# A change to a kernel

A Trainium2 kernel in Tile. Each change is traced through the code before it is run; then its result is given, and at the end why.

## The inputs

From the reference program:

~~~python
D_MODEL = 1024
BATCH = 1
SEQ = 256
DEPTH = 2
N_MIXERS = 3
BLOCK = 128
EPS = 1e-6
NEG = -1e30
SB_HEADS = 16
SB_HEAD_DIM = 64
DIL_GROUPS = ((128, 1), (512, 4), (2048, 16))
DIL_HEADS = 8
DIL_HEAD_DIM = 64
N_BUCKETS = 32
BUCKET_MAX_DIST = 2048
MLA_HEADS = 16
MLA_Q_RANK = 384
MLA_KV_RANK = 256
MLA_NOPE = 64
MLA_ROPE = 32
MLA_V = 64
ROPE_THETA = 10000.0
D_FF = 2816
CONV_W = 3
GRID_W = 64
CTX_LEN = 256
BRANCH_W = 512
NA_HEADS = 8
NA_DH = BRANCH_W // NA_HEADS
NA_WIN_R = 8
NA_WIN_C = 16
DA_HEADS = 4
DA_DH = 64
DA_VD = 2 * DA_DH
DA_QK = DA_HEADS * 2 * DA_DH
GM_GROUPS = 4
GM_CHUNK = 128
GM_GW = BRANCH_W // GM_GROUPS
N_BRANCH = 3
N_EXPERTS = 16
EC_CAPACITY = 2
EXPERT_FF = 1024
Q_BLOCK = 128
ROPE_AXIS = DA_DH // 2
N_MOD = 6
KV_SIZES = (BRANCH_W, BRANCH_W, DA_QK, DA_HEADS * DA_VD)
Q_SIZES = (BRANCH_W, DA_QK, BRANCH_W, BRANCH_W, N_BRANCH * D_MODEL)
KV_COLS = sum(KV_SIZES)
PROJ_COLS = KV_COLS + sum(Q_SIZES)
_drawn_inputs = setup_inputs
def setup_inputs(seed=0):
    out = dict(first_inputs(seed))
    for name, value in second_inputs(seed + 1).items():
        if name != "x":
            out[name + "_2"] = value
    return out
def setup_inputs(seed=0):
    import zlib
    import numpy as np
    out = dict(_drawn_inputs(seed))
    spreads = {}
    factors = {'b_ada_2': 4.487,
     'g_norm1_2': 6.529,
     'g_norm2_2': 8.0,
     'na_rpb_2': 8.0,
     'da_lam_q1_2': 8.0,
     'da_lam_k1_2': 8.0,
     'da_lam_q2_2': 8.0,
     'da_lam_k2_2': 8.0,
     'da_subln_g_2': 8.0,
     'gm_ln_g_2': 8.0,
     'gm_ln_b_2': 8.0,
     'gm_b_s_2': 7.076}
    for name, (base, spread) in spreads.items():
        noise = np.random.default_rng([zlib.crc32(name.encode()), seed]).standard_normal(out[name].shape)
        drawn = base * np.exp(spread * noise) if base else spread * noise
        out[name] = jnp.asarray(drawn.astype(out[name].dtype))
    for name, factor in factors.items():
        out[name] = (out[name] * factor).astype(out[name].dtype)
    return out
~~~

## The kernel

This version passes the check below. Parts that the changes do not touch are left out, as marked.

~~~python
import math
from contextlib import ExitStack
import numpy as np
import concourse.bass as bass
from concourse import mybir
from concourse._compat import with_exitstack
from concourse.masks import make_identity
F32 = mybir.dt.float32
F32R = mybir.dt.float32r
U32 = mybir.dt.uint32
AF = mybir.ActivationFunctionType
ALU = mybir.AluOpType
# ... lines 13 to 16 left out
S = 256
# ... lines 18 to 30 left out
def shape_constants():
# ... lines 32 to 43 left out
    for p in range(128):
        axis, half, f = (p % 64) // 32, (p % 32) // 16, p % 16
# ... lines 46 to 59 left out
def model(ctx, tc, I, out):
    nc = tc.nc
    act, dve, pool_e, pe = nc.scalar, nc.vector, nc.gpsimd, nc.tensor
    def opool(stack, name, bufs=1, **kw):
        return stack.enter_context(tc.tile_pool(name=name, bufs=bufs, **kw))
    per = opool(ctx, "per")
    psum = opool(ctx, "psum", bufs=8, space=PSUM)
    dram = opool(ctx, "dram", space=DRAM)
    def bank(name):
        return psum.tile([128, 512], F32, name=name, tag="ps")
# ... lines 70 to 80 left out
    class Ring:
        def __init__(self, stack, name, n, nh, order=None):
            if order is None:
                self.ps = [opool(stack, name, bufs=n, reuse_waits="tile")]
            else:
                ps = [opool(stack, f"{name}_{i}", reuse_waits="tile") for i in range(n)]
# ... lines 87 to 95 left out
        def split(self, v, p=None):
            k, c = v.shape[1], v.shape[2]
            p = p or self.h
            hi = p.tile([128, 2048], F32R, name="wh", tag="wh")
            hv = hi[:, :k * c].rearrange("p (k c) -> p k c", c=c)
            act.activation(hv, v, AF.Copy)
            lo = p.tile([128, 2048], F32R, name="wl", tag="wl")
# ... lines 103 to 110 left out
    rows = per.tile([128, 128], F32, name="rows")
# ... lines 112 to 124 left out
    Amod = [[[per.tile([128, 8], F32, name=f"A{l}{s}{n}") for n in range(2)] for s in range(2)] for l in range(2)]
# ... lines 126 to 135 left out
    def prologue():
        with ExitStack() as st:
# ... lines 138 to 169 left out
            oh = tp.tile([33, 3, 384], F32, name="oh")
# ... lines 171 to 192 left out
    def run(*units):
        weave(*units)
    def weave(*lists, then=None):
        at = [0] * len(lists)
# ... lines 197 to 199 left out
        for _ in range(sum(len(x) for x in lists)):
# ... lines 201 to 214 left out
        def f():
            if "w" not in st:
                st["w"] = ring.hl(src, k, c)
# ... lines 218 to 226 left out
    def row_rstd(sp, a, b, ja, jb, both=False, rp=None):
        ss = sp.tile([128, 2], F32, name="ss", tag="ss", bufs=4)
        act.activation(ja, a, AF.Square, scale=1.0 / 32, accum_out=ss[:, 0:1])
# ... lines 230 to 237 left out
    HALVES = [[lh, rh], [lh, rh]]
    PIECES = [[lh, rh], [lh, slice(512, 768), slice(768, 1024)]]
# ... lines 240 to 256 left out
    def hl_tile(p, tag, n, w, bufs=1):
        return (p.tile([128, n, w], F32R, name=tag + "h", tag=tag + "h", bufs=bufs),
                p.tile([128, n, w], F32R, name=tag + "l", tag=tag + "l", bufs=bufs))
# ... lines 260 to 273 left out
    def norm_units(sp, x, xn, h, A=None, B=None, g=None, ny=None, alone=False):
        def turned(t, c):
            def f():
# ... lines 277 to 280 left out
                hi, lo = h[0][:, c:c + 4, ts], h[1][:, c:c + 4, ts]
                bv = b.rearrange("p (c q) -> p c q", c=4)
# ... lines 283 to 303 left out
        dve.tensor_tensor(lo, src, hi.bitcast(F32), op=ALU.subtract)
    def u_projT(ring, src, h, evac):
        st = {}
        fetch = fetcher(st, ring, src, 8, 256)
        def half(j):
            def f():
                if j == 0:
                    fetch()
                    st["b"] = bank("b")
                for k in range(8):
                    mm3(st["b"][:, j * 256:j * 256 + 256], sub(st["w"], slice(None), k, slice(j * 128, j * 128 + 128)),
                        sub(h, slice(None), k), k == 0, k == 7)
                if j == 1:
                    evac(st["b"])
# ... lines 318 to 321 left out
    def u_rows(ring, src, h, evac):
        st = {}
        fetch = fetcher(st, ring, src, 8, 256)
        def half(t):
            def f():
                if t == 0:
                    fetch()
                    st["b"] = bank("b")
                for k in range(8):
                    mm3(st["b"][:, t * 256:t * 256 + 256], sub(h, slice(None), k, slice(t * 128, t * 128 + 128)),
                        sub(st["w"], slice(None), k), k == 0, k == 7)
                if t == 1:
                    evac(st["b"])
# ... lines 335 to 338 left out
    def u_out(ring, src, kt, lhs, acc, last=2, fine=False):
        units = []
# ... lines 341 to 344 left out
        def mk(ks, ts, ns=None):
            def f():
                if not acc:
                    acc.extend([[bank("acc")[:, :c.stop - c.start] for c in (PIECES if fine else HALVES)[t]] for t in range(2)])
                for k in ks:
                    fetch(k // 2)
                for t in ts:
                    cs = (PIECES if fine else HALVES)[t]
                    for k in ks:
                        for n in range(len(cs)) if ns is None else ns:
                            mm3(acc[t][n], sub(lhs, slice(None), k, slice(t * 128, t * 128 + 128)),
                                sub(W[k // 2], slice(None), k % 2, cs[n]), k == 0, k == kt - 1)
# ... lines 357 to 363 left out
    def bcast_row(p, src, n, tag, bufs=1):
# ... lines 365 to 377 left out
        h = hl_tile(np_, "hT", 8, S)
        norm_T(np_, xr, xn, h, g=gb)
        return h, bcast_row(np_, I["norm_gains"][l, n + 1], D, "gb", 2)
    def u_mod(ring, l, g):
        st = {}
        def first():
            st["b"] = bank("b")
            mt = st["mt"] = per.tile([128, 512], F32, name="mt", tag="mt", bufs=1)
# ... lines 386 to 390 left out
        def part(k0):
            def f():
                if k0 == 0:
                    first()
                for k in range(k0, k0 + 2):
                    w = ring.load(I["w_ada_2"][l][k * 128:(k + 1) * 128, g * 2048:(g + 1) * 2048], 1, 2048)
                    for j in range(4):
                        pe.matmul(st["b"][32 * j:32 * j + 32], scT[:, k], w[:, 0, j * 512:j * 512 + 512], start=k == 0,
                                  stop=k == 7, skip_group_check=True)
            return f
        def fin():
            mt = st["mt"]
# ... lines 403 to 420 left out
    def shiftcol(l, s, n, c):
        g, j0 = (0, 0) if n == 0 else (1, 2)
        return modT[l][:, g, c % 4, j0 + c // 4, s:s + 1]
    def gate_rows(p, gb, l, n, rowmap, half=None):
# ... lines 425 to 432 left out
        def f(sel, p0):
            dve.tensor_copy(sel, ident[:, p0 + s:p0 + s + 1].to_broadcast([128, 128]))
        return f
    two = lambda b, n: b[:, :2 * n].rearrange("p (j q) -> p j q", j=2)
    def ev_copy(dst, scale=1.0):
# ... lines 438 to 441 left out
    def stick_breaking(l):
        with ExitStack() as st:
# ... lines 444 to 483 left out
                def f():
                    act.activation(LL[bt], LL[bt], AF.Ln, bias=1.0)
                    for p4 in range(4):
                        dve.scalar_tensor_tensor(LL[bt][:, p4], Z[bt][:, p4], 0.0, LL[bt][:, p4], op0=ALU.max, op1=ALU.add)
                    mask(LL[bt])
                return f
            def tr(p):
                def f():
                    z, L = Z[p // 4][:, p % 4], LL[p // 4][:, p % 4]
                    b0, b1 = bank("b"), bank("b")
                    L1 = L[:, :, 256:384]
                    pe.matmul(two(b0, 256), tri, L[:, :, 0:256], start=True, stop=False, skip_group_check=True)
                    pe.matmul(two(b0, 256)[:, :, 128:256], neg1, L1, start=False, stop=True, skip_group_check=True)
                    pe.matmul(two(b1, 128), tri, L1, start=True, stop=True)
                    dve.tensor_tensor(z[:, :, 0:256], two(b0, 256), z[:, :, 0:256], op=ALU.add)
                    dve.tensor_tensor(z[:, :, 256:384], two(b1, 128), z[:, :, 256:384], op=ALU.add)
                    act.activation(z, z, AF.Exp)
                return f
            def av(p):
                def f():
                    z = Z[p // 4][:, p % 4]
                    b = bank("b")
                    for j in range(2):
                        o = b[64 * j:64 * j + 64]
                        hc = slice((2 * p + j) * 64, (2 * p + j) * 64 + 64)
                        pe.matmul(o[:, 0:256], v[:, 0, hc], z[:, j, 0:256], start=True, stop=False, skip_group_check=True)
                        pe.matmul(o[:, 128:256], v[:, 1, hc], z[:, j, 256:384], start=False, stop=True, skip_group_check=True)
                    evac_hl(oT[0][:, p], oT[1][:, p], b[:, 0:256])
# ... lines 512 to 531 left out
    def softmax(sp, src, dst, ndim=2, scaled=True):
# ... lines 533 to 535 left out
        act.activation(dst, src, AF.Exp, bias=nm, accum_out=sm)
        rc = sp.tile([128, 1], F32, name="rc", tag="rc", bufs=8)
# ... lines 538 to 541 left out
    def dilated(l):
        with ExitStack() as st:
# ... lines 544 to 549 left out
            def qk(pp):
# ... lines 551 to 558 left out
                units = []
# ... lines 560 to 564 left out
            def ss(hd):
                pp, p2, j = hd // 4, hd // 2 % 2, hd % 2
                def f():
                    qT, kT, tb = QK[pp]
                    r = slice(64 * j, 64 * j + 64)
                    P = PP[hd] = [ap.tile([128, 3, 128], F32, name="P0", tag="P0", bufs=2),
# ... lines 571 to 584 left out
            def tt(hd):
                def f():
                    P = PP[hd]
                    pt = PT[hd] = ap.tile([128, 3, 384], F32, name="pt", tag="pt", bufs=3)
                    for g in range(3):
                        b = bank("b")
                        pe.transpose(b[:, 0:128], P[0][:, g], ident)
                        pe.transpose(b[:, 128:256], P[1][:, g, 0:128], ident)
                        pe.transpose(b[:, 256:384], P[1][:, g, 128:256], ident)
                        if g == 1:
                            dve.tensor_copy(pt[:, g], b[:, 0:384])
                        else:
                            act.activation(pt[:, g], b[:, 0:384], AF.Copy)
                return f
            def av(p):
                def f():
                    b = bank("b")
                    for g in range(3):
                        for j in range(2):
                            o = b[64 * j:64 * j + 64]
                            hc = slice((2 * p + j) * 64, (2 * p + j) * 64 + 64)
                            pt = PT[2 * p + j]
                            pe.matmul(o[:, 0:256], v[:, g, 0, hc], pt[:, g, 0:256], start=g == 0, stop=False, skip_group_check=True)
                            pe.matmul(o[:, 128:256], v[:, g, 1, hc], pt[:, g, 256:384], start=False, stop=g == 2,
                                      skip_group_check=True)
                    evac_hl(oT[0][:, p], oT[1][:, p], b[:, 0:256])
# ... lines 611 to 614 left out
            units = []
# ... lines 616 to 632 left out
    def conv_ffn(l, mid=None):
        with ExitStack() as st:
# ... lines 635 to 666 left out
            def down(chs):
                for ch in chs:
                    DN[ch][1] = ring.hl(wd[ch * 256:ch * 256 + 256], 2, 1024, hd_ if ch < nch - 1 else hv_)
                for t in range(2):
                    for ch in chs:
                        gT, wdn = DN[ch]
                        for kk in range(2):
                            k = ch * 2 + kk
                            for n in range(2):
                                mm3(acc[t][n], sub(gT, slice(None), kk, slice(t * 128, t * 128 + 128)),
                                    sub(wdn, slice(None), kk, slice(n * 512, n * 512 + 512)), k == 0, k == NF - 1)
# ... lines 678 to 690 left out
            if l == 0:
                run(um[2:])
# ... lines 693 to 699 left out
    late = opool(ctx, "late", side="right")
# ... lines 701 to 703 left out
    pool_e.iota(iota_f, pattern=[[1, 512]], base=0, channel_multiplier=0, allow_small_or_imprecise_dtypes=True)
# ... lines 705 to 710 left out
    pool_e.iota(tokid, pattern=[[128, 2]], base=0, channel_multiplier=1, allow_small_or_imprecise_dtypes=True)
    ones16 = late.tile([16, 128], F32R, name="ones16")
    dve.tensor_scalar(ones16, ident[:16, :], 0.0, 1.0, op0=ALU.mult, op1=ALU.add)
    sh = ExitStack()
    hp = opool(sh, "hp", reuse_waits="tile", side="right")
    HC = []
    def ctx_norm(sp):
        xn = [np_.tile([128, D], F32, name="xn", tag="xn", bufs=2) for _ in range(2)]
        HC.append(hT_tiles(hp))
        norm_T(sp, xc, xn, HC[0], lambda c: Amod[0][1][0][:, c:c + 1], lambda c: shiftcol(0, 1, 0, c), ny=("ny", 1))
    conv_ffn(1, ctx_norm)
    st1.close()
    X = (xr, xc)
    RT = {}
    def u_route(l, s, sp, half, whole, pieces):
        st = {"r": {}, "h2": {}, "b": {}}
        ss, ms = {}, {}
        def prep():
            A = Amod[l][s][1]
# ... lines 730 to 732 left out
            t = half()
            tv = t[:, 0:128].rearrange("p (k e) -> p k e", k=8)
            dve.tensor_tensor(tv, WR[l], B[:, :, None].to_broadcast([128, 8, 16]), op=ALU.mult)
            dve.tensor_reduce(t[:, 128:144], tv.rearrange("p k e -> p e k"), axis=AX.X, op=ALU.add)
            dve.tensor_scalar(t[:, 256:384], ident, 0.0, 1.0, op0=ALU.mult, op1=ALU.add)
# ... lines 738 to 740 left out
        def sq(t, i):
            def f():
                cs = pieces[t]
                n = len(cs)
                if i == 0:
                    ss[t] = late.tile([128, 4], F32, name="ss", tag="ssr", bufs=2)
                c = cs[i]
                act.activation(half()[:, :c.stop - c.start], X[s][:, t, c], AF.Square, scale=1.0 / 32,
                               accum_out=ss[t][:, i:i + 1])
                if n == 3 and i == 1:
                    pool_e.tensor_scalar(ss[t][:, 1:2], ss[t][:, 0:1], ss[t][:, 1:2], None, op0=ALU.add)
                if i == n - 1:
                    pool_e.tensor_scalar(ss[t][:, 3:4], ss[t][:, i - 1:i], ss[t][:, i:i + 1], EPS, op0=ALU.add, op1=ALU.add)
                    st["r"][t] = rpow(late, ss[t][:, 3:4])
            return f
        def tr(t, i, on_act):
            def f():
                c = pieces[t][i]
                b = bank("b")
                if i == 0:
                    st["h2"][t] = whole()
                for k in range(c.start // 128, c.stop // 128):
                    pe.transpose(b[:, k * 128 - c.start:k * 128 - c.start + 128], X[s][:, t, k * 128:k * 128 + 128], ident)
                dst, b = st["h2"][t][:, c], b[:, :c.stop - c.start]
                if on_act:
                    act.activation(dst, b, AF.Copy)
                else:
                    dve.tensor_copy(dst, b)
            return f
        def logits(t, i):
            def f():
                if i == 0:
                    st["b"][t] = bank("b")
                c = pieces[t][i]
                for k in range(c.start // 128, c.stop // 128):
                    pe.matmul(st["b"][t][:, 0:16], st["h2"][t][:, k * 128:k * 128 + 128], WRA[:, k], start=k == 0, stop=k == 7)
            return f
        def soft(t):
            def f():
                if t == 0:
                    st["aff"] = late.tile([128, 2, 16], F32, name="aff", tag="aff")
                aff = st["aff"][:, t]
                dve.scalar_tensor_tensor(aff, st["b"][t][:, 0:16], st["r"][t], BW, op0=ALU.mult, op1=ALU.add)
                mx = late.tile([128, 1], F32, name="mx", tag="mx", bufs=2)
                dve.tensor_reduce(mx, aff, axis=AX.X, op=ALU.max, negate=True)
                sm = late.tile([128, 1], F32, name="smx", tag="smx", bufs=2)
                act.activation(aff, aff, AF.Exp, bias=mx, accum_out=sm)
                dve.reciprocal(sm, sm)
                dve.tensor_scalar(aff, aff, sm, None, op0=ALU.mult)
            return f
        def turned(t):
            def f():
                b = bank("b")
                pe.transpose(b[0:16, 0:128], st["aff"][:, t], ident)
                if t == 0:
                    st["wk"] = per.tile([128, 512], F32, name="wk", tag="mt", bufs=1)[0:16, :].rearrange("p (i q) -> p i q", i=2)
                dve.tensor_copy(st["wk"][:, 0, t * 128:t * 128 + 128], b[0:16, 0:128])
            return f
        def topk():
            val = late.tile([16, 32], F32, name="val", tag=f"val{s}")
            ix = late.tile([16, 32], U32, name="ix", tag="ix")
            for r in range(4):
                sl = slice(8 * r, 8 * r + 8)
                wk, wn = st["wk"][:, r % 2], st["wk"][:, 1 - r % 2]
                dve.max(val[:, sl], wk)
                if r < 3:
                    dve.match_replace(wn, val[:, sl], wk, -1.0)
                dve.max_index(ix[:, sl], val[:, sl], wk)
# ... lines 809 to 815 stand in the diff
        def spread():
            ixf = RT[s][1]
            d = bd()[0:16, 0:512].rearrange("p (e c) -> p e c", c=32)
            dve.tensor_tensor(d, ixf[:, None, :].to_broadcast([16, 16, 32]), ident[:16, :16, None].to_broadcast([16, 16, 32]),
                              op=ALU.mult)
            st["b"] = bank("b")
            pe.matmul(st["b"], ones16, d.rearrange("p e c -> p (e c)"), start=True, stop=True)
        def rows(t):
            return lambda: dve.tensor_scalar(G[:, t], st["b"], tokid[:, t:t + 1], None, op0=ALU.is_equal)
# ... lines 825 to 846 stand in the diff
            kp = opool(st0, "kv")
            cm = kp.tile([128, 64], F32, name="cm")
            nc.sync.dma_start(cm, I["c_colmask"])
            rope = kp.tile([128, 2, S], F32, name="rope")
            nc.sync.dma_start(rope, I["c_rope"])
            rot = kp.tile([128, 128], F32, name="rot")
            nc.sync.dma_start(rot, I["c_rot"])
            kvc = [kp.tile([128, 4, S], F32, name="kac"), kp.tile([128, 2, 512], F32, name="vac"),
                   kp.tile([128, 4, S], F32, name="kbc"), kp.tile([128, 2, 512], F32, name="vbc")]
# ... lines 856 to 858 left out
            ap = opool(st0, "at", reuse_waits="tile")
            NS = 10
            NP = 7
            def slots(n, dt=F32):
                return [sl_.tile([128, 1024], dt, name="s4", tag="s4", bufs=NS) for _ in range(n)]
            v4 = lambda a: a.rearrange("p (k q) -> p k q", q=256)
            v2 = lambda a: a.rearrange("p (k q) -> p k q", q=512)
            def norm(s, alone=False):
                h = hT_tiles(hp)
                return h, norm_units(ap, X[s], slots(2), h, lambda c: Amod[l][s][0][:, c:c + 1], lambda c: shiftcol(l, s, 0, c),
                                     ny=("P", NP), alone=alone)
            def g_k(k, col, h, scale=1.0):
                out = []
                for i in range(2):
                    out += u_projT(ring, win[:, col + i * 256:col + i * 256 + 256], h, ev_copy(flat(k[:, 2 * i:2 * i + 2]), scale))
# ... lines 874 to 879 left out
            def g_rope(parts, h):
                out, last = [], None
                for k, col, scale in parts:
                    for i in range(2):
                        st = {}
                        def ev(b, st=st, scale=scale):
                            raw = st["raw"] = ap.tile([128, 2, S], F32, name="raw", tag="P", bufs=NP)
                            act.activation(flat(raw), b, AF.Copy, scale=scale)
                        def fin(st=st, k=k, i=i):
# ... lines 889 to 891 left out
                            t2 = ap.tile([128, 2, S], F32, name="rt", tag="P", bufs=NP)
                            dve.tensor_tensor(t2, two(b2, 256), rope[:, 1:2].to_broadcast([128, 2, S]), op=ALU.mult)
                            dve.tensor_tensor(raw, raw, rope[:, 0:1].to_broadcast([128, 2, S]), op=ALU.mult)
                            dve.tensor_tensor(k[:, 2 * i:2 * i + 2], raw, t2, op=ALU.add)
                        u = u_projT(ring, win[:, col + i * 256:col + i * 256 + 256], h, ev)
# ... lines 897 to 899 left out
            def g_gate(dst, br, h):
                out = []
                for i in range(4):
                    col = GG + br * D + i * 256
                    def ev(b, i=i):
                        act.activation(dst[i // 2][:, (i % 2) * 512:(i % 2) * 512 + 512], b, AF.Sigmoid)
                    out += u_projT(ring, win[:, col:col + 256], h, ev)
                return out
            def g_branch(m, sg, br, y):
                out = []
                for i in range(2):
                    st = {}
                    fetch = fetcher(st, ring, I["w_branch_2"][l, br][:, i * 512:i * 512 + 512], 4, 512)
                    def mk(c2, i=i, st=st, fetch=fetch):
                        def f():
                            fetch()
                            b = bank("b")
                            for j in range(2):
                                for k in range(4):
                                    f4 = c2 * 2 + j
                                    mm3(b[:, j * 256:j * 256 + 256], sub(st["w"], slice(None), k, slice(f4 * 128, f4 * 128 + 128)),
                                        sub(y, slice(None), k), k == 0, k == 3)
# ... lines 922 to 924 left out
                            else:
                                sl = sg[i][:, c2 * 512:c2 * 512 + 512]
                                dve.tensor_tensor(sl, b, sl, op=ALU.mult)
                                dve.tensor_tensor(ms, ms, sl, op=ALU.add)
# ... lines 929 to 933 left out
            def na_units(isx, qT, ks, vs, y):
                nk = len(ks)
                PP, PT, UU_ = {}, {}, {}
                def bias(hd):
# ... lines 938 to 942 left out
                    pool_e.tensor_tensor(U, U, cm[:, None, :].to_broadcast([128, 6, 64]), op=ALU.add)
                def ss(hd):
                    def f():
                        p, r = hd // 2, slice(64 * (hd % 2), 64 * (hd % 2) + 64)
                        if isx:
                            bias(hd)
                        PP[hd] = []
                        for t in range(2):
# ... lines 951 to 954 left out
                            if isx:
                                e0 = 2 - 2 * t
                                lo = b[:, 256:512].rearrange("p (e c) -> p e c", c=64)
                                dve.tensor_tensor(lo, lo, backwards(UU_[hd][:, e0:e0 + 4]), op=ALU.add)
# ... lines 959 to 962 left out
                def tt(hd):
                    def f():
                        P = PP[hd]
                        pt = PT[hd] = ep.tile([128, 4, S], F32, name="pT", tag="pT", bufs=3)
                        for i in range(nk):
# ... lines 968 to 973 left out
                            if i == 0:
                                act.activation(dstv, b, AF.Copy)
# ... lines 976 to 979 left out
                    def f():
                        b = bank("b")
                        for kt in range(2 * nk):
                            for j in range(2):
                                hd = 2 * p + j
                                pe.matmul(b[64 * j:64 * j + 64, 0:256], vs[kt // 2][:, kt % 2, hd * 64:hd * 64 + 64], PT[hd][:, kt],
                                          start=kt == 0, stop=kt == 2 * nk - 1, skip_group_check=True)
                        evac_hl(y[0][:, p], y[1][:, p], b[:, 0:256])
# ... lines 988 to 996 left out
            def da_units(qT, ks, vs, y):
                nk = len(ks)
                w_ = 256 * nk
                PP, OB, AT = {}, {}, {}
                def ss(u):
                    t, hd = divmod(u, 4)
                    def f():
                        P, R = [], []
                        for c in range(2):
                            r = slice(64 * c, 64 * c + 64)
# ... lines 1007 to 1016 left out
                        dve.scalar_tensor_tensor(P[0][:, :w_], P[0][:, :w_], R[0], P[1][:, :w_], op0=ALU.mult, op1=ALU.add)
                        PP[u] = P[0]
                    return f
                def ta(u):
                    t, hd = divmod(u, 4)
                    def f():
                        if hd == 0:
                            OB[t] = bank("o")
                        b = bank("b")
                        for kt in range(2 * nk):
                            pe.transpose(b[:, kt * 128:kt * 128 + 128], PP[u][:, kt * 128:kt * 128 + 128], ident)
                        at = AT[u] = ap.tile([128, 512], F32, name="aT", tag="P", bufs=NP)
                        act.activation(at[:, :w_], b[:, :w_], AF.Copy)
                    return f
                def av(u):
                    t, hd = divmod(u, 4)
                    def f():
                        at = AT[u]
                        for kt in range(2 * nk):
                            pe.matmul(OB[t][:, hd * 128:hd * 128 + 128], at[:, kt * 128:kt * 128 + 128],
                                      vs[kt // 2][:, kt % 2, hd * 128:hd * 128 + 128], start=kt == 0, stop=kt == 2 * nk - 1,
                                      skip_group_check=True)
                    return f
                def nrm(t):
                    def f():
                        ob = OB[t]
                        sq = st["sq", t] = ep.tile([128, 512], F32, name="sq", tag="sq")
                        act.activation(sq, ob, AF.Square)
                        ss = ap.tile([128, 4], F32, name="ss4", tag="ss4")
                        dve.tensor_reduce(ss, sq.rearrange("p (h d) -> p h d", h=4), axis=AX.X, op=ALU.add)
                        r = rstd(ap, ss, 128, 4)
                        dve.tensor_tensor(sq.rearrange("p (h d) -> p h d", h=4), ob.rearrange("p (h d) -> p h d", h=4),
                                          r[:, :, None].to_broadcast([128, 4, 128]), op=ALU.mult)
                    def g():
                        b = bank("b")
                        for hd in range(4):
                            pe.transpose(b[:, hd * 128:hd * 128 + 128], st["sq", t][:, hd * 128:hd * 128 + 128], ident)
                        bv = b.rearrange("p (h q) -> p h q", h=4)
                        hi, lo = y[0][:, :, t * 128:t * 128 + 128], y[1][:, :, t * 128:t * 128 + 128]
                        act.activation(hi, bv, AF.Identity, scale=gsub[:, l:l + 1])
                        dve.scalar_tensor_tensor(lo, bv, gsub[:, l:l + 1], hi.bitcast(F32), op0=ALU.mult, op1=ALU.subtract)
# ... lines 1058 to 1061 left out
                for u in range(11):
                    if u < 8:
                        out.append(ss(u))
# ... lines 1065 to 1073 left out
            def gm_units(h):
                st = {}
                tl = lambda n: ap.tile([128, 512], F32, name=n, tag="P", bufs=NP)
                def prep():
# ... lines 1078 to 1084 left out
                    act.activation(st["wsT"], b, AF.Copy)
                def ev_v(i):
                    def f(b):
                        if i == 0:
                            (st["vt"],), (st["uT"],) = slots(1), slots(1)
                        act.activation(v2(st["vt"])[:, :, i * 256:i * 256 + 256], b.rearrange("p (t c) -> p t c", t=2),
                                       AF.Gelu_apprx_tanh)
# ... lines 1092 to 1099 left out
                def ln():
                    lng = bcast_row(ap, I["gm_ln_g_2"][l], 512, "P", NP)
                    lnb = bcast_row(ap, I["gm_ln_b_2"][l], 512, "P", NP)
                    for t in range(2):
# ... lines 1104 to 1109 left out
                        dve.tensor_scalar(vt, vt, mv[:, 0:1], r, op0=ALU.subtract, op1=ALU.mult)
                        dve.tensor_tensor(vt, vt, lng, op=ALU.mult)
                        dve.tensor_tensor(vt, vt, lnb, op=ALU.add)
                def mix(y):
                    bs = bcast_row(ap, I["gm_b_s_2"][l].rearrange("g p -> (g p)"), 512, "P", NP)
                    for t in range(2):
# ... lines 1116 to 1120 left out
                        dve.tensor_tensor(yy, b, bs, op=ALU.add)
# ... lines 1122 to 1124 left out
                return gm, ln, mix
            def ysl():
                return v4(slots(1, F32R)[0]), v4(slots(1, F32R)[0])
            def resid(s, acc, gb, tmp, t, n):
                sl = (HALVES if s else PIECES)[t][n]
                dve.tensor_tensor(tmp[:, sl], acc[t][n], gb[:, sl], op=ALU.mult)
                dve.tensor_tensor(X[s][:, t, sl], X[s][:, t, sl], tmp[:, sl], op=ALU.add)
            def half():
                return ap.tile([128, 512], F32, name="P", tag="P", bufs=NP)
            def stream(s, h, start, fill, nxt=None, before_out=None):
                isx = s == 0
                if isx:
                    (kx,), (vx,) = slots(1), slots(1)
                    kx, vx = v4(kx), v2(vx)
                    g1 = g_k(kx, KA, h) + g_v(vx, VA, h)
                    ks, vs = [kvc[0], kx], [kvc[1], vx]
                else:
                    g1 = g_k(kvc[0], KA, h) + g_v(kvc[1], VA, h)
                    ks, vs = [kvc[0]], [kvc[1]]
                qa = v4(slots(1)[0])
# ... lines 1145 to 1170 left out
                gc = g_gate(sg2, 2, h)
                bc = g_branch(m, sg2, 2, yc)
                weave(gc[:4], then=gc[4:])
                mix(yc)
                gb = gate_rows(ap, slots(1)[0], l, 0, one_row(s), half)
                weave(gc[4:], then=bc)
                if nxt is None:
                    R = u_route(l, s, ap, half, lambda: slots(1)[0], PIECES)
                    R["prep"]()
                if before_out:
                    before_out()
                mh, ml = [slots(1, F32R)[0] for i in range(2)], [slots(1, F32R)[0] for i in range(2)]
                lhs = (Cat([v4(a) for a in mh]), Cat([v4(a) for a in ml]))
                acc = []
                uo = u_out(ring, I["w_out_2"][l], 8, lhs, acc, fine=nxt is None)
                def m_hl(u):
                    i, sl = u // 2, slice(u % 2 * 512, u % 2 * 512 + 512)
                    return lambda: evac_hl(mh[i][:, sl], ml[i][:, sl], m[i][:, sl])
                weave([bc[0], m_hl(0), bc[1], m_hl(1), bc[2], m_hl(2), bc[3], m_hl(3)], then=uo)
                if nxt is not None:
# ... lines 1191 to 1193 left out
                    for t in range(2):
                        (tmp,) = slots(1)
                        for n in range(2):
                            resid(s, acc, gb, tmp, t, n)
                    return hn
                weave(uo[:-3])
                (tmp,) = slots(1)
                act.activation(tmp[:, 0:1], mhalf[:, 0:1], AF.Exp)
                tail.enter_context(tc.manual_schedule(engines=ENGINES))
                uo[-3]()
                resid(s, acc, gb, tmp, 0, 0)
                resid(s, acc, gb, tmp, 0, 1)
                R["sq"](0, 0)()
                R["sq"](0, 1)()
                uo[-2]()
                R["tr"](0, 0, True)()
                R["tr"](0, 1, False)()
                (tmp,) = slots(1)
                resid(s, acc, gb, tmp, 1, 0)
                R["sq"](1, 0)()
                R["logits"](0, 0)()
                R["logits"](0, 1)()
                uo[-1]()
                resid(s, acc, gb, tmp, 1, 1)
                R["soft"](0)()
                R["sq"](1, 1)()
                R["tr"](1, 0, True)()
                R["tr"](1, 1, True)()
                resid(s, acc, gb, tmp, 1, 2)
                R["sq"](1, 2)()
                R["logits"](1, 0)()
                R["logits"](1, 1)()
                R["tr"](1, 2, False)()
                R["turned"](0)()
                R["logits"](1, 2)()
                R["soft"](1)()
                R["turned"](1)()
                R["topk"]()
                return R["r"]
            if l == 0:
                hc = HC[0]
            else:
                hc, nu = norm(1, True)
                run(nu)
            if l == 0:
                hx = stream(1, hc, [], [], 0)
                R = u_route(0, 1, ap, half, lambda: slots(1)[0], HALVES)
                route = [R["prep"]] + R["rows"](0) + R["rows"](1) + [R["turned"](0), R["turned"](1), R["topk"]]
                xs = {}
                def ctx_pieces():
                    rc = {}
                    for t in range(2):
                        rc[t] = row_rstd(ap, xc[:, t, lh], xc[:, t, rh], half(), half())
# ... lines 1247 to 1253 stand in the diff
                return r, xs
            else:
                kv = g_k(kvc[0], KA, hc) + g_v(kvc[1], VA, hc) + g_k(kvc[2], KB, hc) + g_v(kvc[3], VB, hc)
                hx, nu = norm(0)
                weave(kv, [lambda: None] * 4 + nu)
                return stream(0, hx, [], u_mod(ring, 1, 2)), None
    def moe(l, ss, hp, sh, r, tail, ctx=None):
        ns = len(ss)
        rep = 4 // ns
        M = 32 * ns
        with ExitStack() as st:
            if ns == 2:
# ... lines 1266 to 1270 left out
            xin = mo.tile([128, 8, 16, ns, 32], F32, name="xin")
            rg = mo.tile([128, 32], F32, name="rg")
            def rowsel(sel, p0):
                sv = sel.rearrange("p (r s c) -> p r s c", r=rep, s=ns)
                for s in range(ns):
                    dve.tensor_copy(sv[:, :, s], ident[:, p0 + s:p0 + s + 1, None].to_broadcast([128, rep, 32]))
            rst = ExitStack()
            rp = opool(rst, "rt", reuse_waits="tile", side="right")
            sel16 = rp.tile([16, 2 * ns, rep, ns, 32], F32, name="sel16")
            pool_e.memset(sel16, 0.0)
            def sel(s):
                si = ss.index(s)
                val, ixf = RT[s]
                dve.tensor_scalar(sel16[:, si, :, si], ixf[:, None, :].to_broadcast([16, rep, 32]), float(256 * si), None,
                                  op0=ALU.add)
                dve.tensor_copy(sel16[:, ns + si, :, si], val[:, None, :].to_broadcast([16, rep, 32]))
            def ld(w, i):
                return ring.load(w[i * 256:i * 256 + 256], 2, 1024)
            def first_product(hb, e, i):
                t1, t3 = ld(I["w_e1_2"][l, e], i), ld(I["w_e3_2"][l, e], i)
                for kk in range(2):
                    k = 2 * i + kk
                    lhs = xin[:, k, e].rearrange("p s c -> p (s c)")
                    fl = dict(start=k == 0, stop=k == 7, skip_group_check=True)
                    for n in range(2):
                        ns_ = slice(n * 512, n * 512 + 512)
                        if ns == 2:
                            pe.matmul(hb[n][0:64], lhs, t1[:, kk, ns_], **fl)
                            pe.matmul(hb[n][64:128], lhs, t3[:, kk, ns_], **fl)
                        else:
                            pe.matmul(hb[0][32 * n:32 * n + 32], lhs, t1[:, kk, ns_], **fl)
                            pe.matmul(hb[0][64 + 32 * n:96 + 32 * n], lhs, t3[:, kk, ns_], **fl)
            def gather(s, xs, engines):
                si = ss.index(s)
                def chunk(c):
                    def f():
                        b = bank("b")
                        cs = slice(c % 4 * 128, c % 4 * 128 + 128)
                        for t in range(2):
                            for i in range(2):
                                pe.matmul(b, xs[c // 4][i][:, t, cs], xs["G"][:, t], start=t == 0 and i == 0, stop=t == 1 and i == 1)
                        bv = b.rearrange("p (e c) -> p e c", c=32)
                        if engines[c % 2] is act:
                            act.activation(xin[:, c, :, si], bv, AF.Identity, scale=Amod[l][s][1][:, c:c + 1],
                                           bias=shiftcol(l, s, 1, c))
                        else:
                            dve.tensor_scalar(xin[:, c, :, si], bv, Amod[l][s][1][:, c:c + 1], shiftcol(l, s, 1, c),
# ... lines 1318 to 1340 stand in the diff
            for i in range(2):
                for si in range(ns):
                    pe.matmul(brg[:, 16 * i:16 * i + 16], sel16[:, i * ns + si].rearrange("p r s c -> p (r s c)"),
                              ident[:16, :16], start=si == 0, stop=si == ns - 1, skip_group_check=True)
            dve.tensor_copy(rg, brg[:, 0:32])
            rst.close()
            sh.close()
            ap = opool(st, "ex", reuse_waits="tile")
            gt = ap.tile([128, D], F32, name="gt")
            for e in range(16):
                w2 = I["w_e2_2"][l, e]
                Se = ap.tile([128, 256 * ns], F32R, name="Se", tag="Se", bufs=1)
                dve.tensor_scalar(Se, iota_f[:, :256 * ns], rg[:, e:e + 1], None, op0=ALU.is_equal)
                nb = ns
                if e:
                    hb = [bank("h") for _ in range(nb)]
                    for i in range(4):
                        first_product(hb, e, i)
                else:
                    hb = hb0
                    gate_rows(ap, gt, l, 1, rowsel)
                hd = ap.tile([128, 512 * nb], F32, name="hd", tag="hd")
                for n in range(nb):
                    ns_ = slice(n * 512, n * 512 + 512)
# ... lines 1365 to 1367 left out
                hT = ap.tile([128, 8, M], F32, name="hT", tag="hT", bufs=1)
# ... lines 1369 to 1371 left out
                if ns == 2:
                    act.activation(hT.rearrange("p k m -> p (k m)"), b, AF.Copy)
                else:
                    act.activation(hT.rearrange("p (n c) m -> p c n m", n=2), b[:, 0:256].rearrange("p (c n m) -> p c n m", n=2, m=32),
                                   AF.Copy)
                yb = [bank("y") for _ in range(2)]
                def product(q, w, k, cols, kk, last):
                    pe.matmul(yb[cols.start // 512][M * q:M * q + M, cols.start % 512:(cols.stop - 1) % 512 + 1], hT[:, k], w,
# ... lines 1380 to 1382 left out
                if e < 15:
# ... lines 1384 to 1388 left out
                    for kk in range(per_g):
                        for n in range(2):
                            cols = slice(n * 512, n * 512 + 512)
# ... lines 1392 to 1394 left out
                else:
                    for n in range(4):
                        cols = slice(n * 256, n * 256 + 256)
# ... lines 1398 to 1402 left out
                for n in range(2):
# ... lines 1404 to 1407 left out
                    for c in range(0, 512, w):
                        c_ = slice(c, c + w)
                        xs_ = slice(n * 512 + c, n * 512 + c + w)
# ... lines 1411 to 1413 left out
                        for s in reversed(ss):
                            for t in range(2):
# ... lines 1416 to 1419 left out
                                x = X[s][:, t, xs_]
                                dve.tensor_tensor(x, x, b[:, :w], op=ALU.add)
    gp = opool(sh, "gp", reuse_waits="tile", side="right")
    tail = ExitStack()
    r, ctx_g = attn_streams(0, hp, tail, ring)
    sth.close()
    moe(0, [0, 1], hp, sh, r, tail, ctx_g)
    hp = opool(sh, "hp", reuse_waits="tile", side="right")
    r, _ = attn_streams(1, hp, tail)
    moe(1, [0], hp, sh, r, tail)
    with ExitStack() as st:
        ap = opool(st, "fin")
        gb = bcast_row(ap, I["g_final_2"], D, "gb")
        xn = [ap.tile([128, D], F32, name="xn", tag="xn", bufs=2) for _ in range(2)]
# ... lines 1434 to 1442 left out
def kernel(**inputs):
# ... lines 1444 to 1447 left out
    arrays, I = {}, {}
# ... lines 1449 to 1454 left out
    out = nc.dram_tensor("out_0_dram", (1, S, D), F32, kind="ExternalOutput").ap()
# ... lines 1456 to 1459 left out
~~~

## The check

Each version is built for the chip and then run in the instruction-level simulator with its race detector on. The run must end, and the outputs must be finite and agree with the reference within bounds. A version can fail by a data race, a semaphore race, a deadlock, NaN or inf, wrong values, a read of memory that it has not written, or a refusal by the build. The simulator fills memory that was never written with NaN and refuses most reads of bytes that still belong to an earlier tile. Tile gives a tile its slot at its first write; tiles of one tag take their slots in the order in which the code first writes them, while other ready work may be reordered; a deadlock over slots is found when the kernel is built.

## Change 1, to the kernel above

~~~diff
--- before.py
+++ after.py
@@ -809,7 +809,10 @@
             ixf = late.tile([16, 32], F32, name="ixf", tag=f"ixf{s}")
             dve.tensor_copy(ixf, ix)
             RT[s] = (val, ixf)
-        rows = lambda t: [u for i in range(len(pieces[t])) for u in (sq(t, i), tr(t, i, i == 0), logits(t, i))] + [soft(t)]
+        def rows(t):
+            each = range(len(pieces[t]))
+            return [lambda: [sq(t, i)() for i in each]] + [tr(t, i, i == 0) for i in each] + \
+                [lambda: [u() for u in [logits(t, i) for i in each] + [soft(t)]]]
         return dict(prep=prep, sq=sq, tr=tr, logits=logits, soft=soft, turned=turned, rows=rows, topk=topk, r=st["r"])
     def u_onehot(s, bd, G):
         st = {}
@@ -825,22 +828,32 @@
         return [spread, rows(0), rows(1)]
     def u_pieces(s, r, hp, tmp=None):
         xs = {}
-        def part(t, n):
+        def at(t, n):
+            if n not in xs:
+                xs[n] = [a.rearrange("p k q -> p (k q)").rearrange("p (t d) -> p t d", t=2) for a in hl_tile(hp, f"hT{n}", 4, S)]
+            return X[s][:, t, n * 512:n * 512 + 512], xs[n][0][:, t], xs[n][1][:, t]
+        def hi(t, n):
             def f():
-                if n not in xs:
-                    xs[n] = [a.rearrange("p k q -> p (k q)").rearrange("p (t d) -> p t d", t=2) for a in hl_tile(hp, f"hT{n}", 4, S)]
-                x = X[s][:, t, n * 512:n * 512 + 512]
-                hi, lo = (a[:, t] for a in xs[n])
-                if tmp is None:
-                    act.activation(hi, x, AF.Copy, scale=r[t])
-                    dve.scalar_tensor_tensor(lo, x, r[t], hi.bitcast(F32), op0=ALU.mult, op1=ALU.subtract)
-                else:
-                    y = tmp()
-                    pool_e.tensor_scalar(y, x, r[t], None, op0=ALU.mult)
-                    pool_e.tensor_copy(hi, y)
-                    pool_e.tensor_tensor(lo, y, hi.bitcast(F32), op=ALU.subtract)
+                x, h, _ = at(t, n)
+                act.activation(h, x, AF.Copy, scale=r[t])
             return f
-        return [part(t, n) for n in range(2) for t in range(2)], xs
+        def lo(t, n):
+            def f():
+                x, h, l = at(t, n)
+                dve.scalar_tensor_tensor(l, x, r[t], h.bitcast(F32), op0=ALU.mult, op1=ALU.subtract)
+            return f
+        def slow(t, n):
+            def f():
+                x, h, l = at(t, n)
+                y = tmp()
+                pool_e.tensor_scalar(y, x, r[t], None, op0=ALU.mult)
+                pool_e.tensor_copy(h, y)
+                pool_e.tensor_tensor(l, y, h.bitcast(F32), op=ALU.subtract)
+            return f
+        tn = [(t, n) for n in range(2) for t in range(2)]
+        if tmp is not None:
+            return xs, [slow(*i) for i in tn]
+        return xs, [hi(*i) for i in tn], [lo(*i) for i in tn]
     def attn_streams(l, hp, tail, ring0=None):
         win = I["w_in_2"][l]
         with ExitStack() as st0:
@@ -1247,7 +1260,7 @@
                     xs["G"] = gp.tile([128, 2, 512], F32R, name="G", tag="G")
                     xs["gp"] = gp
                     run(u_onehot(1, lambda: ap.tile([16, 512], F32R, name="bd", tag="P", bufs=NP), xs["G"]))
-                    units, pc = u_pieces(1, rc, hp, half)
+                    pc, units = u_pieces(1, rc, hp, half)
                     run(units)
                     xs.update(pc)
                 r = stream(0, hx, route, u_mod(ring, 1, 1), before_out=ctx_pieces)
@@ -1318,23 +1331,30 @@
                                               op0=ALU.mult, op1=ALU.add)
                     return f
                 return [chunk(c) for c in range(8)]
-            px, xs = u_pieces(0, r, hp)
+            xs, px, pl = u_pieces(0, r, hp)
             gx = gather(0, xs, (dve, act))
+            gc = gather(1, ctx, (act, act)) if ns == 2 else []
             hb0 = [bank("h") for _ in range(ns)]
             if ns == 2:
                 sel(1)
-                gc = gather(1, ctx, (act, act))
-                run(gc[:6])
-            G = (ctx["gp"] if ctx else rp).tile([128, 2, 512], F32R, name="G", tag="G")
-            oh = u_onehot(0, lambda: per.tile([128, 512], F32R, name="bd", tag="mt", bufs=1), G)
-            oh[0]()
-            run(gc[6:] if ns == 2 else [])
-            xs["G"] = G
-            px[0](), oh[1](), px[1](), oh[2]()
-            gx[0](), gx[1](), px[2](), px[3](), gx[2]()
-            for i in range(4):
-                first_product(hb0, 0, i)
-                run(gx[3 * i + 3:3 * i + 6])
+            run(gc[:4])
+            run(px[:2])
+            run(gc[4:5])
+            xs["G"] = (ctx["gp"] if ctx else rp).tile([128, 2, 512], F32R, name="G", tag="G")
+            oh = u_onehot(0, lambda: per.tile([128, 512], F32R, name="bd", tag="mt", bufs=1), xs["G"])
+            run([oh[0], pl[0], oh[1], pl[1], oh[2]])
+            run(gx[:2])
+            first_product(hb0, 0, 0)
+            run(gc[5:6])
+            run(gx[2:4])
+            first_product(hb0, 0, 1)
+            run(gc[6:])
+            run(px[2:])
+            run(pl[2:])
+            run(gx[4:6])
+            first_product(hb0, 0, 2)
+            run(gx[6:])
+            first_product(hb0, 0, 3)
             sel(0)
             tail.close()
             brg = bank("rg")
~~~

### Trace

1. Hunks in order.
- `rows(t)` in `u_route`: 2n+... interleaved units become one unit for all `sq`, one `tr` unit per piece, and one unit for all `logits` plus `soft`. It touches tags "P", "s4", "ssr" and "ps", among others.
- `u_pieces`: `part` is split into `hi` (ScalarE), `lo` (VectorE) and `slow` (GpSimd). It touches `hT0h/l` and `hT1h/l` in `hp`. The return order becomes `xs` first, then one or two unit lists.
- `ctx_pieces`: unpacking becomes `pc, units`.
- `moe`: unpacking becomes `xs, px, pl`; `gc` is built for both values of `ns`; the order of `gc`, `px`, `pl`, `oh`, `gx` and `first_product` is rewritten. It touches tag "G" of `gp`, tag "mt" of `per`, tag "ps", `xin` and the weight ring.

2. `rows(t)`. The only printed caller uses HALVES, so `each` is `range(2)`. For t=0 the list is: `sq(0,0)` and `sq(0,1)` in one unit; `tr(0,0,True)`; `tr(0,1,False)`; then `logits(0,0)`, `logits(0,1)`, `soft(0)`. Does each Python name exist before it is used? `ss[t]` is made in `sq` at i=0, and `st["r"][t]` at i=1, before `soft`. `st["h2"][t] = whole()` is made in `tr` at i=0, before `logits`. `st["b"][t]` is made in `logits` at i=0. `t` is a parameter of `rows`, so the lambdas bind the right value. The accumulation covers k=0..3, then k=4..7, with `start=k == 0` and `stop=k == 7`, as one group in one bank. The group bank is now opened after the two transpose banks, so fewer banks are held at once. The weave that consumes `start` is in omitted lines 1145-1170; the number of units per t falls from 7 to 4, and nothing printed indexes that list. No fault shown here.

3. `u_pieces`. `at(t, n)` makes the pair once per n: [128, 4, 256] flattens to 1024 and is viewed as t=2, d=512, so `xs[n][0][:, t]` is [128, 512], matching `X[s][:, t, n*512:n*512+512]`. `tn` gives (0,0), (1,0), (0,1), (1,1), the old order. `hi` writes F32R on ScalarE and `lo` reads `h.bitcast(F32)` on VectorE. Is each `lo` traced after its `hi`? In `moe`, `run(px[:2])` precedes `pl[0]` and `pl[1]`, and `run(px[2:])` precedes `run(pl[2:])`. Yes. The instructions and operands of `slow` are those of the removed branch, all in SBUF.

4. `ctx_pieces`. With `tmp=half` the function returns two items, `xs, [slow...]`, and `pc, units` takes them in that order. `run(units)` fills `pc` with keys 0 and 1 before `xs.update(pc)`. In `moe`, `tmp` is None, so three items are returned and three are taken. This closes.

5. `moe`, second layer (`ss=[0]`, `ctx` None). `gc=[]`, so all of its slices are empty. `G` comes from `rp`. `oh[0]` builds `bd` and the spread matmul, `oh[1]` writes G[:, 0], `oh[2]` writes G[:, 1], with `pl[0]` and `pl[1]` between them. `gx[0]` and `gx[1]` read `xs[0]` (c//4 = 0) and G, all written. `first_product(hb0, 0, 0)` reads `xin[:, 0]` and `xin[:, 1]`, written by `gx[0:2]`. Product 1 needs chunks 2 and 3, from `gx[2:4]`. Product 2 needs 4 and 5, from `gx[4:6]` after `px[2:]` and `pl[2:]`. Product 3 needs 6 and 7, from `gx[6:]`. This layer is ordered.

6. `moe`, first layer (`ns=2`), chunk coverage of stream 1: product 0 takes chunks 0 and 1, done by `gc[:4]`; product 1 takes 2 and 3, also done; product 2 takes 4 and 5, done by `gc[4:5]` and `gc[5:6]`; product 3 takes 6 and 7, done by `gc[6:]`. So `xin` is written before each product reads it.

7. Tag "G" in the first layer. Who owns the slot? `ctx_pieces` does `xs["G"] = gp.tile([128, 2, 512], F32R, name="G", tag="G")` and `xs["gp"] = gp`; `moe` does `(ctx["gp"] if ctx else rp).tile([128, 2, 512], F32R, name="G", tag="G")`. `gp = opool(sh, "gp", reuse_waits="tile", side="right")` has the default `bufs=1`. Both G tiles therefore share one slot. The new one can take it only when the old one is released, and the release depends on every accessor of the old one.

8. Which accesses to the old G remain at the new G's first write? Every `gc` chunk runs `pe.matmul(b, xs[c // 4][i][:, t, cs], xs["G"][:, t], ...)` with `xs` = `ctx`. In the old order `run(gc[:6])` and `run(gc[6:] ...)` both preceded `oh[1]`, so all eight chunks came before the first write of the new G. In the new order, before `oh[1]` come `gc[:4]` and `gc[4:5]`: chunks 0..4. The first write is `dve.tensor_scalar(G[:, t], st["b"], ...)` in `oh[1]`. Chunk 5 comes at `run(gc[5:6])`, after `run(gx[:2])` and `first_product(hb0, 0, 0)`. Chunks 6 and 7 come at `run(gc[6:])`, after `gx[2:4]` and product 1. So the release of the old G needs chunks 5, 6 and 7, all traced later.

9. Could those chunks be moved ahead of the blocked `oh[1]`? Their inputs, `ctx[1]` and the old G, are ready. But the first layer's `stream(0, ...)` runs with `nxt` None and executes `tail.enter_context(tc.manual_schedule(engines=ENGINES))`; `tail.close()` comes only after `sel(0)`. The whole reordered section lies inside that manual schedule. `ENGINES` is in an omitted line, so the finding should not rest on it alone.

10. A second chain that does not need it: every bank comes from `psum.tile(..., tag="ps")` with 8 slots, and tiles of one tag are first written in code order. `gx[0]`'s bank `b` is first written by a matmul that reads the new G (`xs["G"][:, t]` with the new `xs`). Chunk 5's bank is first written after that in the code. So chunk 5's first matmul cannot precede `gx[0]`'s first matmul, even if the scheduler is free elsewhere.

11. Closing the loop: `gx[0]` waits for G[:, 0] from `oh[1]`; `oh[1]` waits for the shared slot; the slot waits for chunks 5, 6 and 7 to read the old G; chunk 5 waits behind `gx[0]`, by "ps" order and by program order under the manual schedule. No wait in that ring is met from outside.

12. Tag "mt". `bd` in `oh[0]` follows `wk`, whose last readers are in `topk`, traced in `stream` earlier. That slot is free. `hT0` and `hT1` of `hp` are reused after `ctx_pieces`: are the ctx pieces still read by `gc` when `px` makes new ones? The ctx pair `hT0h`/`hT0l` is read by chunks 0..3, all in `gc[:4]`, before `px[:2]` writes the new `hT0`. The pair `hT1` is read by chunks 4..7, all traced before `run(px[2:])`. That order was handled; only G was passed over.

13. Weighing. The hunks on `rows`, `u_pieces` and the unpacking hold. The slot of "G" makes a cycle on every schedule that keeps "ps" order. It arises over slots, so the build should find it before any value is computed. A stale read of the old G would need the slot given away early, which the release rule excludes. The expected first failure is a deadlock in the first layer's `moe`.

Verdict before the run: it deadlocks (chance of passing: 4 in 100).

### Result

The version deadlocked.

~~~text
DeadlockException: Deadlock detected!
Tile w_19323 (needed by I-19324, InstDMACopy from kernel.py::94) is waiting for a slot of tag 'w8' of pool 'late' (bufs=1); all of that tag's slots are held by xc_4998.
Tile w_13424 (needed by I-13425, InstDMACopy from kernel.py::94) is waiting for a slot of tag 'w8' of pool 'rE0_8' (bufs=1); all of that tag's slots are held by w_13182.
Tile w_13434 (needed by I-13435, InstDMACopy from kernel.py::94) is waiting for a slot of tag 'w8' of pool 'rE0_9' (bufs=1); all of that tag's slots are held by w_13184.
Tile w_13436 (needed by I-13437, InstDMACopy from kernel.py::94) is waiting for a slot of tag 'w8' of pool 'rE0_10' (bufs=1); all of that tag's slots are held by w_13212.
Tile w_13446 (needed by I-13447, InstDMACopy from kernel.py::94) is waiting for a slot of tag 'w8' of pool 'rE0_11' (bufs=1); all of that tag's slots are held by w_13214.
Tile G_13161 (needed by I-13167, InstTensorScalarPtr from kernel.py::827) is waiting for a slot of tag 'G' (without tag= or offset=, a tile's tag is its name) of pool 'gp' (bufs=1); all of that tag's slots are held by G_12643.
Tile w_13448 (needed by I-13449, InstDMACopy from kernel.py::94) is waiting for a slot of tag 'w8' of pool 'rE0_0' (bufs=1); all of that tag's slots are held by w_13254.
Tile w_13476 (needed by I-13477, InstDMACopy from kernel.py::94) is waiting for a slot of tag 'w8' of pool 'rE0_3' (bufs=1); all of that tag's slots are held by w_13256.
Tile w_13478 (needed by I-13479, InstDMACopy from kernel.py::94) is waiting for a slot of tag 'w8' of pool 'rE0_1' (bufs=1); all of that tag's slots are held by w_13278.
Tile w_13480 (needed by I-13481, InstDMACopy from kernel.py::94) is waiting for a slot of tag 'w8' of pool 'rE0_2' (bufs=1); all of that tag's slots are held by w_13280.
Tile w_13560 (needed by I-13561, InstDMACopy from kernel.py::94) is waiting for a 
  line 1476, in kernel: with _tile.TileContext(nc) as tc:
~~~

## Trying a fix

Steps 7 to 11 found this fault: G_13161 waits at line 827, in `rows`, for the one slot of tag 'G' in 'gp', held by G_12643. The printed `w8` waits likely follow; the message is cut. A repair must trace chunks 5 to 7 before `oh[1]`, adding no space.

~~~diff
--- before.py
+++ after.py
@@ -1343,11 +1343,9 @@
             xs["G"] = (ctx["gp"] if ctx else rp).tile([128, 2, 512], F32R, name="G", tag="G")
             oh = u_onehot(0, lambda: per.tile([128, 512], F32R, name="bd", tag="mt", bufs=1), xs["G"])
-            run([oh[0], pl[0], oh[1], pl[1], oh[2]])
+            run([oh[0], pl[0]] + gc[5:] + [oh[1], pl[1], oh[2]])
             run(gx[:2])
             first_product(hb0, 0, 0)
-            run(gc[5:6])
             run(gx[2:4])
             first_product(hb0, 0, 1)
-            run(gc[6:])
             run(px[2:])
             run(pl[2:])
~~~

All eight context chunks now read the old G before `oh[1]` first writes the new one, so its release depends on nothing behind that write. Both `hT` pairs are still read before `px` replaces them. The spread bank stays open over three more chunks, which hold banks only until their evacuation, and no SBUF is added. The second layer has an empty `gc`. What remains is a fault that the deadlock hid, in omitted lines or in later values. Chance of passing: 87 in 100.

The patched version passed the check.

The run confirms that reading the old `G` in all eight chunks before `oh[1]` ends the deadlock; the patched version was not run on a chip. It cures the fault and gives up the intended interleaving of chunks 5 to 7 with `gx` and the first two products. "A repair must trace chunks 5 to 7 before `oh[1]`" is false: a second slot for "G" would also break the cycle, at 4 KiB per partition, untested here.

## Why change 1 failed

Tile gives the one "G" slot of `gp` to the next tile only after every accessor of the old one, and the unchanged `gather` reads `xs["G"][:, t]` in every chunk. The earlier kernel was protected by `run(gc[:6])` and `run(gc[6:] if ns == 2 else [])`, both before `oh[1]`.

On a chip. The build stops while the instructions are being ordered, so no program exists and nothing reaches a chip.

The trace in hindsight. The forecast of a deadlock was right. Steps 7 and 8 decided it by counting which `gc` chunks come before `oh[1]`, and step 10 closed the ring through "ps" order. Step 1 miscounted the old list of `rows` as "2n+..." units: it has 3n+1, the 7 that step 2 counts for two pieces. The finding does not depend on it. Step 2 left the `weave` consumer of `start` open, and step 9 left `ENGINES` open; both lie in omitted lines, and the finding rests on neither. The failing build computes no values, so it does not test those of `rows` and `u_pieces`; the patched version keeps those lines and passes, though no run tested them alone. No second fault showed.

To carry over. When work is reordered and a later tile must take the slot of an earlier tile of its tag, list every access to the earlier tile, reads and writes, and check whether each is traced before the later tile's first write. If one is not, check whether it sits behind an instruction that needs the later tile.
